# A change to a kernel

A Trainium2 kernel in Tile. Each change is traced through the code before it is run; then its result is given, and at the end why.

## The inputs

From the reference program:

~~~python
D_MODEL = 1024
BATCH = 1
SEQ = 256
DEPTH = 2
GRID_W = 64
CTX_LEN = 256
N_ADA = 9
FFN_DIM = 2816
RMS_EPS = 1e-6
ROPE_THETA = 10000.0
Q_BLOCK = 128
MLA_HEADS = 8
MLA_NOPE = 64
MLA_ROPE = 32
MLA_V = 64
MLA_Q_LORA = 256
MLA_KV_LORA = 128
MLA_SCALE = (MLA_NOPE + MLA_ROPE) ** -0.5
GLA_HEADS = 4
GLA_DK = 64
GLA_DV = 128
GLA_GATE_RANK = 16
GLA_GATE_TEMP = 16.0
GLA_CHUNK = 64
GQA_HEADS = 8
GQA_KV_HEADS = 2
GQA_HEAD_DIM = 64
GQA_SCALE = GQA_HEAD_DIM ** -0.5
HY_WIDTH = 512
HY_ORDER = 2
HY_SHORT = 3
HY_BANDS = 16
HY_EMB = 2 * HY_BANDS + 1
HY_HIDDEN = 64
HY_SIN_FREQ = 1.0
HY_DECAY_TARGET = 1e-2
HY_SHORT_DECAY_PCT = 0.3
HY_LONG_DECAY_PCT = 1.5
HY_FILTER_OUT_STD = 0.01
N_BRANCH = 4
BRANCH_WIDTH = 512
P_IN = sum(IN_SIZES)
kernel_name = "hybrid_parallel_mla_gla_gqa_hyena_dit_block"
~~~

The reference program's inputs, by name, type and shape:

~~~text
x: float32 [1, 256, 1024]
c: float32 [1, 1024]
ctx: float32 [1, 256, 1024]
c_ctx: float32 [1024]
ada_w: float32 [2, 1024, 9216]
ada_b: float32 [2, 9216]
norm_g: float32 [2, 3, 1024]
ffn_w_gate: float32 [2, 2, 1024, 2816]
ffn_w_up: float32 [2, 2, 1024, 2816]
ffn_w_down: float32 [2, 2, 2816, 1024]
w_in: float32 [2, 1024, 8384]
mla_q_norm_g: float32 [2, 256]
mla_w_uq: float32 [2, 256, 768]
mla_kv_norm_g: float32 [2, 128]
mla_w_ukv: float32 [2, 128, 1024]
gla_w_gate: float32 [2, 2, 16, 256]
gla_b_gate: float32 [2, 2, 256]
gla_norm_g: float32 [2, 128]
gqa_q_norm_g: float32 [2, 64]
gqa_k_norm_g: float32 [2, 64]
hy_sconv_w: float32 [2, 3, 1536]
hy_sconv_b: float32 [2, 1536]
hy_filt_w1: float32 [2, 33, 64]
hy_filt_b1: float32 [2, 64]
hy_filt_w2: float32 [2, 64, 64]
hy_filt_b2: float32 [2, 64]
hy_filt_w3: float32 [2, 64, 2048]
hy_filt_bias: float32 [2, 2, 512]
w_branch: float32 [2, 4, 512, 1024]
w_out: float32 [2, 1024, 1024]
final_g: float32 [1024]
~~~

## The kernel

This version passes the check below. Parts that the changes do not touch are left out, as marked.

~~~python
import math
from contextlib import ExitStack
import numpy as np
import concourse.bass as bass
import concourse.tile as tile
from concourse import mybir
F32 = mybir.dt.float32
F32R = mybir.dt.float32r
I32 = mybir.dt.int32
AF = mybir.ActivationFunctionType
ALU = mybir.AluOpType
AX = mybir.AxisListType
PSUM = bass.MemoryType.PSUM
P = 128
D = 1024
KD = 8
L = 256
NT = 512
DEPTH = 2
FFN = 2816
KF = FFN // P
EPS = 1e-6
PAIRS = ((0, 2), (1, 3), (4, 5), (6, 8), (7, 9), (10, 11), (12, 14), (13, 15), (16, 17))
GROUPS = ((0, 8), (8, 16), (16, 22))
VEC = {}
_o = 0
for _n, _w in (("norm_g", DEPTH * 3 * KD), ("ada_b", DEPTH * 72), ("final_g", KD), ("q_g", DEPTH * 2),
               ("kv_g", DEPTH), ("gla_b", DEPTH * 4), ("gla_g", DEPTH), ("sw", DEPTH * 36), ("sb", DEPTH * 12),
               ("hb", DEPTH * 2)):
    VEC[_n] = (_o, _w)
    _o += _w
NVEC = _o
TAB = {}
_o = 0
for _n, _w in (("kcos", 64), ("ksin", 64), ("spec", 2)):
    TAB[_n] = (_o, _w)
    _o += _w
NTAB = _o
SIZES = (256, 128, 32, 256, 256, 512, 32, 512, 512, 128, 128, 1536, 4096)
OFF = np.concatenate([[0], np.cumsum(SIZES)])
(O_CQ, O_CKV, O_KR, O_BQ, O_BK, O_BV, O_LR, O_OG, O_GQ, O_GK, O_GV, O_DP, O_GATE, _) = [int(v) for v in OFF]
AHEAD = 200
FIRST = 2000
NF = 7
SHARE_W = 1
PHASES = {"first": {"fh": 11, "fl": 9, "hp": 8, "aw": 6, "ft": 5},
          "ffn": {"fh": 16, "fl": 10, "aw": 8},
          "mix": {"y": 8, "o": 16, "p": 11, "g": 10},
          "end": {"o": 12},
          "end1": {"mp": 9, "mg": 8, "qp": 9, "qg": 7},
          "end2": {"p": 11, "y": 4, "Yh": 4, "Yl": 4, "lv": 6, "lg": 4}}
SHARE = {"first": {"x": "v"},
         "ffn": {"x": "v"},
         "mix": {k: v for v, ks in (("v", "x hv mv lv"), ("p", "hp hH mp qp lp yh"), ("g", "hg mg qg lg yl"),
                                    ("y", "Yh Yl")) for k in ks.split()},
         "end": {"x": "v", "hv": "v", "mv": "v", "hg": "v", "hp": "p", "hH": "p", "yh": "p"}}
HEAD = 5
TM = ("ck", "vr", "cq", "gq0", "gq1", "bv0", "bv1", "og0", "og1")
MLA_SCALE = 96 ** -0.5
GQA_SCALE = 64 ** -0.5
def axial(dim):
    half = dim // 4
    freqs = (np.float32(10000.0) ** (-np.arange(half, dtype=np.float32) / np.float32(half))).astype(np.float32)
    t = np.arange(L)
    cs, sn = [], []
    for pos in (t // 64, t % 64):
        ang = pos.astype(np.float32)[:, None] * freqs[None, :]
        c, s = np.cos(ang).astype(np.float32), np.sin(ang).astype(np.float32)
        cs += [c, c]
        sn += [-s, s]
    return np.concatenate(cs, 1), np.concatenate(sn, 1)
def swap_cols(dim):
    half = dim // 4
    i = np.arange(dim)
    return np.where(i % (2 * half) < half, i + half, i - half)
def tables():
    T = {}
    tab = np.zeros((P, NTAB), np.float32)
    def put(n, a):
        o, w = TAB[n]
        tab[:, o:o + w] = a.reshape(P, w)
# ... lines 82 to 84 left out
    T["mtab"] = np.concatenate([np.tile(c.T, (4, 1)), np.tile(s.T, (4, 1))], 1)
    c, s = axial(64)
    T["gtab"] = np.stack([c, s]).reshape(2, 2, P, 64).transpose(2, 0, 1, 3).reshape(P, 256)
    sc = np.ones((P, NT), np.float32)
    sc[:64, 0::64] = 0.0
    sc[64:, 63::64] = 0.0
# ... lines 91 to 99 left out
    t = np.arange(L)
    ang = 2 * np.pi * ((t[:, None] * t[None, :]) % 512) / 512
    fre, fim = np.cos(ang), -np.sin(ang)
    ifim = fim.copy()
# ... lines 104 to 107 left out
    f = np.linspace(1e-4, 15, 16, dtype=np.float32)
    fw = w[:, None] * f[None, :]
    T["feat"] = np.concatenate([tl[:, None], np.cos(fw), -np.sin(fw)], -1).T
    dl = np.abs(np.linspace(math.log(1e-2) / 1.5, math.log(1e-2) / 0.3, 512, dtype=np.float32))
    wf = np.exp(-tl[:, None] * dl[None, :]).astype(np.float32)
    T["win"] = wf.reshape(2, P, 512)
    return T
def pack(inp):
    g = {k: np.asarray(v) for k, v in inp.items()}
    A = {}
    A["xT"] = np.concatenate([g["x"][0], g["ctx"][0]], 0).T.reshape(KD, P, NT)
    A["cc"] = np.stack([g["c"][0], g["c_ctx"]], -1).reshape(KD, P, 2).transpose(1, 0, 2)
    aw = g["ada_w"].reshape(DEPTH, KD, P, 18, 512)[:, :, :, np.array(PAIRS)]
    A["ada"] = aw.transpose(0, 3, 1, 2, 4, 5).reshape(DEPTH, 9, KD, P, 1024)
    gu = np.stack([g["ffn_w_gate"], g["ffn_w_up"]], 2)
    A["gu"] = (gu.reshape(DEPTH, 2, 2, KD, P, KF, P).transpose(0, 1, 5, 2, 4, 3, 6)
# ... lines 124 to 127 left out
    def put(n, a):
        o, w = VEC[n]
        v[:, o:o + w] = a.reshape(P, w)
# ... lines 131 to 155 left out
    def tiles(o, n, m=P):
        return (wi[..., o:o + n].reshape(DEPTH, KD, P, n // m, m).transpose(0, 3, 2, 1, 4)
                .reshape(DEPTH, n // m, P, KD * m))
# ... lines 159 to 182 left out
class Net:
    def __init__(self, ctx, tc, A, out):
        self.tc, self.nc, self.A, self.out = tc, tc.nc, A, out
        pool = lambda n, b, **k: ctx.enter_context(tc.tile_pool(name=n, bufs=b, **k))
# ... lines 187 to 202 left out
    def phase(self, name, sub=None):
        self.scopes[1].close()
        if sub is None:
            self.scopes[0].close()
            self.base = dict(self.fixed)
        self.pools = self.base if sub is None else dict(self.base)
        for k, b in PHASES[sub or name].items():
            self.pools[k] = self.scopes[sub is not None].enter_context(
                self.tc.tile_pool(name=f"{sub or name}_{k}", bufs=b, reuse_waits="tile"))
        self.lane = SHARE[name]
    def psa(self, i, name="acc"):
        return self.acc[i].tile([P, 512], F32, tag=f"acc{i}", name=name)
    def pss(self, name="S"):
        return self.sps.tile([P, 512], F32, tag="S", name=name)
    def pst(self, name="T"):
        return self.tps.tile([P, 512], F32, tag="T", name=name)
    def tl(self, kind, name, n=512, dt=F32):
        kind = self.lane.get(kind, kind)
        if kind not in self.pools:
            k = ("lr", "wlg", "scan", "mask", "F", "Bm", "STl", "STc").index(name)
            return self.up.tile([P, n], dt, tag=f"ul{k}", name=name)
        return self.pools[kind].tile([P, n], dt, tag=kind, name=name)
    def pair(self, kind, name, n=512, kind2=None):
        if n <= 256:
            x = self.tl(kind, name, 512, F32R)
            return x[:, :n], x[:, 256:256 + n]
        return self.tl(kind, name, n, F32R), self.tl(kind2 or kind, name, n, F32R)
    def packed(self, kind, name, n, count):
        q = 512 // n
        x = [self.tl(kind, name) for _ in range(count // q)]
        return [x[i // q][:, i % q * n:i % q * n + n] for i in range(count)]
    def t(self, name="t", dt=F32):
        return self.tl("t", name, 512, dt)
    def ld(self, tile, src):
        self.nc.sync.dma_start(out=tile, in_=src)
        return tile
    def first(self):
        return self.tc.high_priority(offset=AHEAD)
    def mm(self, out, l, r, start, stop):
        self.nc.tensor.matmul(out, l, r, start=start, stop=stop)
    def mm3(self, out, w, x, start, stop):
        self.mm(out, w[0], x[0], start, False)
        self.mm(out, w[0], x[1], False, False)
        self.mm(out, w[1], x[0], False, stop)
    def two(self, h, l, src, eng=None):
        self.nc.scalar.copy(h, src)
        (eng or self.nc.vector).tensor_sub(l, src, h)
    def two_scaled(self, h, l, src, sc):
        self.nc.scalar.activation(h, src, AF.Identity, scale=sc)
        self.nc.vector.scalar_tensor_tensor(out=l, in0=src, scalar=sc, in1=h, op0=ALU.mult, op1=ALU.subtract)
    def raw(self, ap, n, rows=P):
        r = self.wr.tile([P, 1024], F32, tag="wr", name="wr")
        self.nc.sync.dma_start(out=r[:rows, :n], in_=ap)
        return r
    def weights(self, ap, n, rows=P, piece=512):
        with self.tc.high_priority(offset=-self.ahead):
            return self.pieces(self.raw(ap, n, rows), n, rows, min(piece, n))
    def pieces(self, r, n, rows, piece):
        parts = []
        for o in range(0, n, piece):
            m = min(piece, n - o)
            h = self.wh.tile([P, 512], F32R, tag="wh", name="wh")
            l = self.wl.tile([P, 512], F32R, tag="wl", name="wl")
            self.piece += 1
            eng = self.nc.gpsimd if self.share and self.piece % self.share == 0 else None
            self.two(h[:rows, :m], l[:rows, :m], r[:rows, o:o + m], eng)
            parts.append((h, l))
        def at(c, m):
            h, l = parts[c // piece]
            c %= piece
            return h[:rows, c:c + m], l[:rows, c:c + m]
        return at
    def tr(self, out, src):
        p = src.shape[0]
        self.nc.tensor.transpose(out, src, self.ident[:p, :p])
    def tiny(self, name, n=16, dt=F32):
        return self.sm.tile([P, 16], dt, tag=name, name=name)[:, :n]
    def rsqrt(self, out, ss, n, scale):
        nc = self.nc
        v, vh, y, a = (self.tiny(x, n) for x in ("rs_v", "rs_vh", "rs_y", "rs_a"))
        i = self.tiny("rs_i", n, I32)
        nc.vector.tensor_scalar(out=v, in0=ss, scalar1=scale, scalar2=EPS, op0=ALU.mult, op1=ALU.add)
        nc.vector.tensor_single_scalar(i, v.bitcast(I32), 1, op=ALU.arith_shift_right)
        nc.vector.tensor_scalar(out=y.bitcast(I32), in0=i, scalar1=-1.0, scalar2=float(0x5f3759df),
                                op0=ALU.mult, op1=ALU.add)
        nc.vector.tensor_scalar_mul(vh, v, -0.5)
        for it in range(3):
            nc.vector.tensor_mul(a, y, y)
            nc.vector.tensor_mul(a, a, vh)
            nc.vector.scalar_tensor_tensor(out=out if it == 2 else y, in0=a, scalar=1.5, in1=y,
                                           op0=ALU.add, op1=ALU.mult)
    def load(self):
        nc, A, c = self.nc, self.A, self.const
        def ld(name, shape, src, dt=F32):
            t = c.tile(shape, dt, name=name)
            nc.sync.dma_start(out=t, in_=src)
            return t
        cc = ld("cc", [P, KD, 2], A["cc"])
        vec = ld("vec", [P, NVEC], A["vec"])
        self.v = {n: vec[:, o:o + w] for n, (o, w) in VEC.items()}
        self.ident = ld("ident", [P, P], A["ident"])
        tab = ld("tab", [P, NTAB], A["tab"])
        self.tab = {n: tab[:, o:o + w] for n, (o, w) in TAB.items()}
        self.ones = c.tile([P, 1], F32, name="ones")
        nc.vector.memset(self.ones, 1.0)
        cs = c.tile([P, KD, 32], F32, name="cs")
        nc.vector.memset(cs, 0.0)
        th = c.tile([P, KD, 2], F32, name="th")
        nc.scalar.activation(th, cc, AF.Tanh, scale=0.5)
        nc.vector.tensor_scalar(out=th, in0=th, scalar1=1.0, scalar2=0.5, op0=ALU.add, op1=ALU.mult)
        nc.vector.tensor_mul(cs[:, :, 0:2], th, cc)
        self.cs = cs
        self.xd = [self.dram.tile([KD, P, NT], F32, name=f"xd{l}") for l in range(DEPTH)]
        self.sp = {}
        self.hs = self.dram.tile([DEPTH, 2, 5, P, 512], F32, name="hs")
    def load_x(self, src, n=NT):
        self.x = []
        for k in range(KD):
            t = self.tl("x", "x")
            self.nc.sync.dma_start(out=t[:, :n], in_=src[k][:, :n])
            self.x.append(t)
    def ada(self, l, i):
        nc = self.nc
        if l not in self.mod:
            self.mod[l] = self.const.tile([P, 72, 2], F32, name=f"mod{l}")
        ps = self.pss("ada")
        n0, n1 = PAIRS[i]
        for k in range(KD):
            src = self.A["ada"][l, i, k]
            w = self.ld(self.tl("aw", "aw", 1024), src)
            w = [w[:, :512], w[:, 512:]]
            for e in range(2):
                r = 32 * (2 * (k % 2) + e)
                self.mm(ps[r:r + 32, :], self.cs[:, k, :], w[e], k < 2, k >= KD - 2)
        ev = self.t("adaev")
        nc.scalar.copy(ev, ps)
        T = self.pst("adaT")
        for q in range(4):
            self.tr(T[:, P * q:P * q + P], ev[:, P * q:P * q + P])
        T5 = T.rearrange("p (q e n z) -> p n q z e", q=4, e=2, n=2)
        w = 4 * (n1 - n0)
        dst = self.mod[l][:, 4 * n0:4 * n0 + 2 * w, :].rearrange("p (n q) s -> p n q s", n=2)
        bias = self.v["ada_b"][:, l * 72 + 4 * n0:l * 72 + 4 * n0 + 2 * w].rearrange("p (n q) -> p n q", n=2)
        r = self.sm.tile([P, 2, 4, 2], F32, tag="adar", name="adar")
        for e in range(2):
            nc.vector.tensor_reduce(out=r[:, e], in_=T5[:, e, :, 0:2, :], axis=AX.X, op=ALU.add)
            nc.vector.tensor_add(dst[:, e, :4, :], r[:, e], bias[:, e, :4].unsqueeze(2).to_broadcast([P, 4, 2]))
    def gain(self, l, i):
        t = self.sm.tile([P, KD, 2], F32, tag="G", name="G")
        g = self.v["norm_g"][:, (l * 3 + i) * KD:(l * 3 + i + 1) * KD]
        sc = self.mod[l][:, (3 * i + 1) * KD:(3 * i + 2) * KD, :]
        self.nc.vector.scalar_tensor_tensor(out=t, in0=sc, scalar=1.0, in1=g.unsqueeze(2).to_broadcast([P, KD, 2]),
                                            op0=ALU.add, op1=ALU.mult)
        return t, self.mod[l][:, 3 * i * KD:(3 * i + 1) * KD, :]
    def gate(self, l, i, f):
        t = self.sm.tile([P, KD, 2], F32, tag="gt", name="gt")
        self.nc.vector.tensor_scalar_mul(t, self.mod[l][:, (3 * i + 2) * KD:(3 * i + 3) * KD, :], f)
        return t
    def norm(self, G, sh, n, spill=None, split=False):
        nc = self.nc
        nt = n // P
        acc = self.t("nacc")
        st = self.pst("st")
        for k in range(KD):
            if spill is not None:
                nc.sync.dma_start(out=spill[k][:, :n], in_=self.x[k][:, :n])
            if k == 0:
                nc.scalar.activation(acc[:, :n], self.x[k][:, :n], AF.Square)
                continue
            sq = self.t("sq")
            nc.scalar.activation(sq[:, :n], self.x[k][:, :n], AF.Square)
            if k < KD - 1:
                nc.gpsimd.tensor_add(acc[:, :n], acc[:, :n], sq[:, :n])
        for src, last in ((acc, False), (sq, True)):
            for t in range(nt):
                self.mm(st[:, t:t + 1], src[:, t * P:t * P + P], self.ones, not last and t == 0, last and t == nt - 1)
        rs = self.tiny("rs", nt)
        self.rsqrt(rs, st[:, :nt], nt, 1.0 / D)
        B = self.pst("B")
        for t in range(nt):
            self.tr(B[:, t * P:t * P + P], rs[:, t:t + 1].to_broadcast([P, P]))
        if sh is None:
            for k in range(KD):
                o = self.t("fo")
                nc.vector.scalar_tensor_tensor(out=o[:, :n], in0=self.x[k][:, :n], scalar=G[:, k:k + 1],
                                               in1=B[:, :n], op0=ALU.mult, op1=ALU.mult)
                nc.sync.dma_start(out=self.out[k], in_=o[:, :n])
            return None
        u = []
        for k in range(KD):
            tmp = self.t("utmp")
            a = self.up.tile([P, 512], F32R, tag=f"uh{k}", name="uh")
            b = self.up.tile([P, 512], F32R, tag=f"ul{k}", name="ul")
            for s in range(n // L):
                c = slice(s * L, s * L + L)
                h, lo = ((a, b)[s][:, :L], (a, b)[s][:, L:]) if split else (a[:, c], b[:, c])
                nc.vector.scalar_tensor_tensor(out=tmp[:, c], in0=self.x[k][:, c], scalar=G[:, k, s:s + 1],
                                               in1=B[:, c], op0=ALU.mult, op1=ALU.mult)
                nc.scalar.activation(h, tmp[:, c], AF.Identity, bias=sh[:, k, s:s + 1], scale=1.0)
                nc.vector.scalar_tensor_tensor(out=lo, in0=tmp[:, c], scalar=sh[:, k, s:s + 1],
                                               in1=h, op0=ALU.add, op1=ALU.subtract)
            u.append((a, b))
        if not split:
            return lambda k, c0, c1: (u[k][0][:, c0:c1], u[k][1][:, c0:c1])
        def at(k, c0, c1):
            x, o = u[k][c0 // L], c0 // L * L
            return x[:, c0 - o:c1 - o], x[:, L + c0 - o:L + c1 - o]
        at.step = L
        return at
    def fm(self, p, w, u, n, m=P):
        q = min(n, getattr(u, "step", n))
        for c in range(0, n, q):
            for k in range(KD):
                self.mm3(p[:m, c:c + q], w(k * m, m), u(k, c, c + q), k == 0, k == KD - 1)
    def tm(self, ap, u, toks):
        ps = [self.psa(0, "tm") for _ in toks[::2]]
        for c in range(2):
            w = self.weights(ap[c], 1024)
            for t in toks:
                for j in range(4):
                    k = 4 * c + j
                    out = ps[t // 2][:, t % 2 * 256:t % 2 * 256 + 256]
                    self.mm3(out, u(k, t * P, t * P + P), w(j * 256, 256),
                             k == 0 and t % 2 == 0, k == KD - 1 and t % 2 == 1)
            if c == 0:
                yield
        return ps
    def ffn(self, l, f, u, n, gt, filler=()):
        nc, A = self.nc, self.A
        filler = list(filler)
        for g0, g1 in GROUPS:
            hs = []
            for j in range(g0, g1):
                ps = []
                for e in range(2):
                    w = self.weights(A["gu"][l, f, j, e], 1024)
                    p = self.psa(e, "gu")
                    self.fm(p, w, u, n)
                    ps.append(p)
                t = self.t("ft")
                nc.scalar.activation(t[:, :n], ps[0][:, :n], AF.Tanh, scale=0.5)
                nc.vector.scalar_tensor_tensor(out=t[:, :n], in0=t[:, :n], scalar=1.0, in1=ps[0][:, :n],
                                               op0=ALU.add, op1=ALU.mult)
                nc.vector.tensor_mul(t[:, :n], t[:, :n], ps[1][:, :n])
                h, lo = self.pair("fh", "hh", n, "fl")
                self.two(h[:, :n], lo[:, :n], t[:, :n])
                hs.append((h, lo))
                for _ in range(2 if j < 8 else 1):
                    if filler:
                        filler.pop(0)()
            if gt.__class__ is tuple:
                gt = self.gate(*gt)
            q = g1 - g0
            for m in range(KD):
                w = self.weights(A["dn"][l, f, m, :, g0 * P:g1 * P], q * P)
                p = self.psa(m % 2, "dn")
                for j in range(q):
                    self.mm3(p[:, :n], w(j * P, P), (hs[j][0][:, :n], hs[j][1][:, :n]),
                             j == 0, j == q - 1)
                self.resid(p, m, n, gt)
    def resid(self, p, m, n, gt):
        for s in range(n // L):
            c = slice(s * L, s * L + L)
            self.nc.vector.scalar_tensor_tensor(out=self.x[m][:, c], in0=p[:, c], scalar=gt[:, m, s:s + 1],
                                                in1=self.x[m][:, c], op0=ALU.mult, op1=ALU.add)
    def spill(self, l, key, i, n=512):
        t = self.tl("m", key)
        return t, lambda: self.nc.sync.dma_start(out=self.sp[l, key][i][:, :n], in_=t[:, :n])
    def prep(self, l, u, nq):
        nc, A = self.nc, self.A
        n = nq * P
        copies = (nc.scalar.copy, nc.vector.tensor_copy)
        for key in TM + ("bq", "bk"):
            self.sp[l, key] = self.dram.tile([2, P, 512], F32, name=f"sp_{key}{l}")
        for i, key in enumerate(TM):
            toks = range(nq if key in ("cq", "gq0", "gq1", "og0", "og1") else 4)
            if key == "og0":
                for kk, m, sc in (("bk", NT, 1.0), ("bq", n, 0.125)):
                    for c in range(2):
                        p = self.psa(0, kk)
                        self.fm(p, self.weights(A["w_" + kk][l, c], 1024), u, m)
                        x, put = self.spill(l, kk, c, m)
                        nc.scalar.activation(x[:, :m], p[:, :m], AF.Copy, scale=sc)
                        put()
                        yield
            ps = yield from self.tm(A["w_tm"][l, i], u, toks)
            for b, p in enumerate(ps):
                x, put = self.spill(l, key, b)
                if key in ("og0", "og1"):
                    nc.scalar.activation(x, p, AF.Tanh, scale=0.5)
                    nc.vector.scalar_tensor_tensor(out=x, in0=x, scalar=1.0, in1=p, op0=ALU.add, op1=ALU.mult)
                else:
                    copies[b % 2](x, p)
                put()
            yield
    def softmax(self, S, nk, scale):
        nc = self.nc
        mx, nb, rs, ri = (self.tiny(x, 1) for x in ("sx_m", "sx_b", "sx_s", "sx_r"))
        nc.vector.reduce_max(out=mx, in_=S[:, :nk], axis=AX.X)
        nc.vector.tensor_scalar_mul(nb, mx, -scale)
        p = self.t("P")
        nc.scalar.activation(p[:, :nk], S[:, :nk], AF.Exp, bias=nb, scale=scale, accum_out=rs)
        nc.vector.reciprocal(ri, rs)
        nc.vector.tensor_scalar_mul(p[:, :nk], p[:, :nk], ri)
        return p
    def attend(self, kind, heads, score, v, scale, s, dst):
# ... lines 509 to 512 left out
        for j in range(2):
            pt = [self.tl(kind, "pt") for _ in range(nkt // 2)]
            for i in range(2):
                S = self.pss("S")
                score(j, 2 * s + i, S[:, :nkt * P], slice(k0 * P, NT))
                p = self.softmax(S, nkt * P, scale)
                T = self.pst("PT")
                for kt in range(nkt):
# ... lines 521 to 526 left out
        O = self.pst("O")
# ... lines 528 to 546 left out
    def mla(self, l, nq, out):
        nc, A = self.nc, self.A
# ... lines 549 to 554 left out
        qtab = self.ld(self.tl("mp", "qtab"), A["mtab"])
        ss = self.tiny("m_ss", 8)
        if nq < 4:
            nc.vector.memset(ss, 1.0)
        for t in range(4):
            j = self.t("junk")
            if t < nq:
                nc.scalar.activation(j[:, :256], cqs[t], AF.Square, scale=1.0 / 16, accum_out=ss[:, t:t + 1])
            nc.scalar.activation(j[:, 256:384], cks[t], AF.Square, scale=1.0 / 16, accum_out=ss[:, 4 + t:5 + t])
        nc.vector.tensor_scalar_mul(ss[:, 4:8], ss[:, 4:8], 2.0)
        rs = self.tiny("m_rs", 8)
        self.rsqrt(rs, ss, 8, 1.0)
        krp = self.tl("mg", "krp")
        for t in range(4):
            if t < nq:
                nc.vector.tensor_scalar_mul(cqs[t], cqs[t], rs[:, t:t + 1])
            nc.scalar.activation(cks[t], cks[t], AF.Copy, scale=rs[:, 4 + t:5 + t])
            kr, o = part("vr", t, 128, 32), krp[:, 96 * t + 64:96 * t + 96]
            nc.gpsimd.memset(krp[:, 96 * t:96 * t + 64], 0.0)
            if t < 2:
                b = self.sm.tile([P, 64], F32, tag="krb", name="krb")
# ... lines 576 to 584 left out
        for k in (2, 3, 0, 1):
            T = self.pst("aT")
            w = n if k < 2 else NT
            for t in range(w // P):
                c = slice(t * P, t * P + P)
# ... lines 590 to 599 left out
            else:
                self.two(kb[0][0][64:96], kb[0][1][64:96], T[64:96])
                for i in (1, 2):
                    for e in range(2):
                        nc.gpsimd.tensor_copy(kb[i][e][64:96], kb[0][e][64:96])
        yield
        w = self.weights(A["w_uv"][l], 512)
# ... lines 607 to 630 left out
        for hp in range(4):
# ... lines 632 to 635 left out
            for j in range(2):
# ... lines 637 to 645 left out
                r = rot[h // 4][32 * (h % 4):32 * (h % 4) + 32]
                nc.gpsimd.tensor_copy(qh[64:96, :L], r[:, :L])
                nc.gpsimd.tensor_copy(ql[64:96, :L], r[:, L:])
                qs.append((qh, ql))
            yield
            def score(j, t, S, keys):
                c = slice(t * P, t * P + P)
                self.mm3(S, (qs[j][0][:96, c], qs[j][1][:96, c]), (ks[j][0][:96, keys], ks[j][1][:96, keys]), True, True)
# ... lines 654 to 659 left out
    def gqa(self, l, nq, out):
        nc, A = self.nc, self.A
# ... lines 662 to 672 left out
        def rope(o, src, e, t, heads):
            w = heads * 64
            o3, s3 = (x.rearrange("p (h d) -> p h d", h=heads) for x in (o, src))
            if t >= 2:
                nc.vector.tensor_mul(o3, s3, gv[:, 128 * e:128 * e + 64].unsqueeze(1).to_broadcast([P, heads, 64]))
                return
            b = self.t("rpb")
            nc.vector.tensor_mul(o3, s3, gt[:, e, 0, t].unsqueeze(1).to_broadcast([P, heads, 64]))
            self.swapmul(b[:, :w], src, gt[:, e, 1, t], heads, 16)
            nc.gpsimd.tensor_add(o, o, b[:, :w])
        def normed(x, heads):
            w = heads * 64
            sq = self.t("gsq")
            nc.scalar.activation(sq[:, :w], x, AF.Square)
            ss, rs = self.tiny("g_ss", heads), self.tiny("g_rs", heads)
            nc.vector.tensor_reduce(out=ss, in_=sq[:, :w].rearrange("p (h d) -> p h d", h=heads), axis=AX.X, op=ALU.add)
            self.rsqrt(rs, ss, heads, 1.0 / 64)
            x3 = x.rearrange("p (h d) -> p h d", h=heads)
            nc.vector.tensor_mul(x3, x3, rs.unsqueeze(2).to_broadcast([P, heads, 64]))
            return x
        gval = [self.ld(self.tl("qp", "gval"), self.sp[l, "vr"][b]) for b in range(2)]
        kr = self.tl("qg", "kr")
        for b in range(2):
            k = self.ld(self.tl("qg", "gk"), self.sp[l, "ck"][b])
            x = self.t("gkn")[:, :256]
            nc.gpsimd.tensor_copy(x.rearrange("p (t d) -> p t d", t=2),
                                  k.rearrange("p (t d) -> p t d", t=2)[:, :, :P])
            normed(x, 4)
# ... lines 701 to 703 left out
        T = self.pst("kT")
# ... lines 705 to 723 left out
        for hp in range(4):
            T = self.pst("qT")
# ... lines 726 to 733 left out
            def score(j, t, S, keys):
                c = slice(t * P, t * P + P)
                self.mm(S, qs[j][:, c], ks[kv][0][:, keys], True, False)
                self.mm(S, qs[j][:, c], ks[kv][1][:, keys], False, True)
            dst = self.pair("o", "oc", n)
# ... lines 739 to 744 left out
    def gla(self, l, nq, out):
        nc, A = self.nc, self.A
# ... lines 747 to 749 left out
        T = pst("lrT")
# ... lines 751 to 763 left out
        FB = [self.tl("lp", "F"), self.tl("lp", "Bm")]
# ... lines 765 to 769 left out
        for h in range(4):
# ... lines 771 to 781 left out
            nc.scalar.activation(a, a, AF.Exp, scale=-1.0)
            nc.scalar.activation(a, a, AF.Ln, bias=1.0)
            nc.vector.tensor_scalar(out=la, in0=pre, scalar1=b, scalar2=0.0, op0=ALU.add, op1=ALU.min)
            nc.vector.tensor_sub(la, la, a)
            bc, dk = a, la
            nc.vector.tensor_tensor_scan(out=bc[:64], data0=sc[:64], data1=la[:64], initial=0.0,
                                         op0=ALU.mult, op1=ALU.add)
            nc.vector.tensor_tensor_scan(out=bc[64:, ::-1], data0=sc[64:, ::-1], data1=la[64:, ::-1], initial=0.0,
                                         op0=ALU.mult, op1=ALU.add)
            b3 = bc.rearrange("p (c t) -> p c t", t=64)
            e1 = self.t("e1")
            eL = self.tiny("eL", 8)
            for e, last in ((0, 63), (1, 0)):
                q = slice(64 * e, 64 * e + 64)
                bl = b3[q, :, last:last + 1]
                nc.vector.tensor_sub(dk[q].rearrange("p (c t) -> p c t", t=64), b3[q], bl.to_broadcast([64, 8, 64]))
                nc.scalar.activation(eL[q], b3[q, :, last], AF.Exp, scale=1.0 / 16)
            nc.scalar.activation(dk, dk, AF.Exp, scale=-1.0 / 16)
            nc.scalar.activation(e1[:, :n], bc[:, :n], AF.Exp, scale=1.0 / 16)
            ki = bc
            nc.scalar.activation(ki[:, :n], bc[:, :n], AF.Exp, scale=-1.0 / 16)
            nc.vector.tensor_mul(qd[:, :n], qd[:, :n], e1[:, :n])
            nc.vector.tensor_mul(ki[:, :n], kd[:, :n], ki[:, :n])
            nc.vector.tensor_mul(kd, kd, dk)
            yield
            for e in range(2):
                X = pss("AT")
# ... lines 809 to 815 left out
            AT = self.tl("lg", "ATs")
            nc.gpsimd.tensor_add(AT[:, :n], FB[0][:, :n], FB[1][:, :n])
            T = pst("keT")
            for t in range(4):
# ... lines 820 to 822 left out
            U = [pss("U0"), pst("U1")]
# ... lines 824 to 827 left out
            ST = [self.tl("lp", "STl"), self.tl("lp", "STc")]
            state = lambda c: ST[c // 4][:, (c % 4) * P:(c % 4) * P + P]
            for q, order in ((slice(0, 64), (4, 5, 6, 7, 0, 1, 2, 3)), (slice(64, 128), (7, 6, 5, 4, 3, 2, 1, 0))):
                if nq == 4:
                    nc.vector.memset(state(order[0])[q], 0.0)
                for i in range(7):
# ... lines 834 to 837 left out
                    else:
                        nc.vector.scalar_tensor_tensor(out=state(d)[q], in0=state(c)[q], scalar=eL[q, c:c + 1], in1=up,
                                                       op0=ALU.mult, op1=ALU.add)
            yield
            O = pst("Og")
            for t in range(nq):
                c = slice(t * P, t * P + P)
                self.mm(O[:, c], AT[:, c], v(t, h), True, False)
                for e in range(2):
                    ch = 2 * t + e
                    self.mm(O[64 * e:64 * e + 64, c], qd[:, ch * 64:ch * 64 + 64], state(ch), False, True)
            z = self.t("z")
            z3 = z[:, :n].rearrange("p (t d) -> p t d", d=P)
            nc.scalar.activation(z[:, :n], O[:, :n], AF.Square)
            ss, rs = self.tiny("l_ss", nq), self.tiny("l_rs", nq)
            nc.vector.tensor_reduce(out=ss, in_=z3, axis=AX.X, op=ALU.add)
            self.rsqrt(rs, ss, nq, 1.0 / P)
            for t in range(nq):
                c = slice(t * P, t * P + P)
                nc.vector.scalar_tensor_tensor(out=z[:, c], in0=O[:, c], scalar=rs[:, t:t + 1],
                                               in1=sg(t, h), op0=ALU.mult, op1=ALU.mult)
            T = pst("obT")
            for t in range(nq):
# ... lines 861 to 865 left out
    def dft(self, n):
        f = []
        for i in range(n):
            r = self.raw(self.A["dft"][i], 512)
            h, l = self.tl("hp", "dfth", 512, F32R), self.tl("hp", "dftl", 512, F32R)
            self.two(h, l, r[:, :512])
            f.append((h, l))
        return f
    def ft(self, name):
        return self.tl("ft", name) if self.early else self.t(name)
    def fps(self, i, name):
        return self.psa(i, name) if self.early else (self.pss, self.pst)[i](name)
    def sin(self, out, ps, b):
        nc = self.nc
        a, k = self.ft("sa"), self.ft("sk")
        A, K = a[:64, :L], k[:64, :L]
        nc.vector.tensor_scalar(out=A, in0=ps, scalar1=b, scalar2=None, op0=ALU.add)
        nc.vector.tensor_scalar(out=K, in0=A, scalar1=float(0.5 / math.pi), scalar2=12582912.0, op0=ALU.mult, op1=ALU.add)
        nc.vector.tensor_scalar(out=K, in0=K, scalar1=-12582912.0, scalar2=None, op0=ALU.add)
        for c in (6.28125, 0.0019350051879882812, 3.0199159819567e-07):
            nc.vector.scalar_tensor_tensor(out=A, in0=K, scalar=-c, in1=A, op0=ALU.mult, op1=ALU.add)
        nc.vector.tensor_scalar(out=A, in0=A, scalar1=3.1415925, scalar2=-3.1415925, op0=ALU.min, op1=ALU.max)
        nc.scalar.activation(out, A, AF.Sin)
    def filters(self):
        nc, A = self.nc, self.A
        F = self.dft(2)
# ... lines 892 to 895 left out
        for l in range(DEPTH):
# ... lines 897 to 908 left out
            for od in range(2):
# ... lines 910 to 913 left out
                for t in range(2):
# ... lines 915 to 924 left out
                    d = self.ft("hdif")
                    nc.gpsimd.tensor_sub(d, f[0], f[1])
                    nc.gpsimd.tensor_add(f[0], f[0], f[1])
                    r = []
                    for x in (f[0], d):
# ... lines 930 to 935 left out
                for m in range(2):
                    for e in range(2):
# ... lines 938 to 941 left out
                        x = self.ft("spx")
                        nc.scalar.activation(x, p, AF.Copy, scale=sp[:, m:m + 1])
                        if m == 0 and e == 1:
                            nc.gpsimd.memset(x[0:1], 0.0)
                        nc.sync.dma_start(out=self.hs[l, od, 2 * m + e], in_=x)
                        if m == 0 and e == 0:
# ... lines 948 to 956 left out
    def hyena(self, l, u, nseq, out):
        nc, A = self.nc, self.A
        n = nseq * L
        def conv(i, z):
            p = self.psa(1, "dp")
            self.fm(p, self.weights(A["w_dp"][l, i], 1024), u, n)
            w = [self.v["sw"][:, l * 36 + j * 12 + i:l * 36 + j * 12 + i + 1] for j in range(3)]
            nc.scalar.activation(z[:, :n], p[:, :n], AF.Identity, scale=w[1],
                                 bias=self.v["sb"][:, l * 12 + i:l * 12 + i + 1])
            z3, p3 = (x[:, :n].rearrange("p (s t) -> p s t", t=L) for x in (z, p))
            nc.vector.scalar_tensor_tensor(out=z3[:, :, 1:], in0=p3[:, :, :L - 1], scalar=w[0], in1=z3[:, :, 1:],
                                           op0=ALU.mult, op1=ALU.add)
            nc.vector.scalar_tensor_tensor(out=z3[:, :, :L - 1], in0=p3[:, :, 1:], scalar=w[2], in1=z3[:, :, :L - 1],
                                           op0=ALU.mult, op1=ALU.add)
        src = self.packed("hv", "hv", n, 4)
        for i in range(4):
            conv(8 + i, src[i])
            yield
        F = self.dft(3)
        for od in range(2):
            zt = []
            for t in range(2 * nseq):
                T = self.pst("zT")
                for c in range(4):
                    self.tr(T[:, c * P:c * P + P], src[c][:, t * P:t * P + P])
                h, lo = self.tl("o", "zth", 512, F32R), self.tl("o", "ztl", 512, F32R)
                self.two(h, lo, T)
                zt.append((h, lo))
            yield
            H = [self.ld(self.tl("hH", "H"), self.hs[l, od, i]) for i in range(5)]
# ... lines 987 to 995 left out
            for s in range(nseq):
                Y = []
                for m in range(2):
# ... lines 999 to 1009 left out
                    nc.vector.tensor_mul(d, pz[1], H[4] if m == 0 else H[2])
                    nc.gpsimd.tensor_sub(a, a, b)
                    nc.gpsimd.tensor_add(c, c, d)
                    for x in (a, c):
                        Y.append(self.pair("Yh", "Y", 512, "Yl"))
# ... lines 1015 to 1032 left out
        out.extend(dst)
    def merge(self, l, b, ob, u, n, first=False, last=None):
        nc, A = self.nc, self.A
        if first:
            self.y = self.packed("y", "y", n, KD)
        for mp in range(4):
            wb = self.weights(A["w_br"][l, b, mp], 1024)
            for e in range(2):
# ... lines 1041 to 1043 left out
                t = self.tl("m", "mt")
                if n == NT:
                    nc.scalar.activation(t[:, :n], pg[:, :n], AF.Tanh, scale=0.5)
                    p = self.psa(1, "br")
                else:
                    p = pg[:, n:]
                for k in range(4):
                    self.mm3(p[:, :n], wb(e * 512 + k * P, P), (ob[k][0][:, :n], ob[k][1][:, :n]), k == 0, k == 3)
                if n < NT:
                    nc.scalar.activation(t[:, :n], pg[:, :n], AF.Tanh, scale=0.5)
                y = self.y[m]
                nc.vector.scalar_tensor_tensor(out=y if first else t[:, :n], in0=t[:, :n], scalar=1.0, in1=p[:, :n],
                                               op0=ALU.add, op1=ALU.mult)
                if not first:
                    nc.vector.tensor_add(y, y, t[:, :n])
                if last is not None:
                    h, lo = self.pair("yh", "yh", n, "yl")
                    self.two(h[:, :n], lo[:, :n], y)
                    last.append((h, lo))
                yield
    def weave(self, chains, fill):
        chains = list(chains)
        more = True
        while chains or more:
            for c in list(chains):
                with self.first():
                    self.ahead = AHEAD
                    if next(c, 0) is not None:
                        chains.remove(c)
                    self.ahead = 0
            more = next(fill, 0) is None
    def mixer(self, l, u, last):
        nseq = 1 if last else 2
        self.phase("end" if last else "mix")
        nq, n = 2 * nseq, nseq * L
        oa, ob, oc, od, y = [], [], [], [], []
        if last:
            self.phase("end", "end1")
            self.share = SHARE_W
            prep = self.prep(l, u, nq)
            for _ in range(2 * HEAD):
                next(prep)
            self.weave([self.mla(l, nq, oa), self.gqa(l, nq, oc)], prep)
            self.phase("end", "end2")
            def merges():
                yield from self.merge(l, 0, oa, u, n, first=True)
                yield from self.merge(l, 2, oc, u, n)
            self.weave([self.hyena(l, u, nseq, od), self.gla(l, nq, ob)], merges())
            for _ in self.merge(l, 3, od, u, n):
                pass
            self.share = 0
        else:
            self.weave([self.hyena(l, u, nseq, od)], self.prep(l, u, nq))
            self.weave([self.mla(l, nq, oa)], self.merge(l, 3, od, u, n, first=True))
            self.weave([self.gqa(l, nq, oc)], self.merge(l, 0, oa, u, n))
            self.weave([self.gla(l, nq, ob)], self.merge(l, 2, oc, u, n))
        for _ in self.merge(l, 1, ob, u, n, last=y):
            pass
        self.load_x(self.xd[l], n)
        gt = self.gate(l, 1, 0.5)
        for m in range(KD):
            w = self.weights(self.A["w_out"][l, m], 1024)
            p = self.psa(m % 2, "wo")
            self.fm(p, w, lambda k, c0, c1: (y[k][0][:, c0:c1], y[k][1][:, c0:c1]), n)
            self.resid(p, m, n, gt)
    def run(self):
        self.load()
        self.phase("first")
        f = self.filters()
        self.early = True
        next(f)
        with self.tc.high_priority(offset=FIRST):
            self.ada(0, 0)
            self.load_x(self.A["xT"])
            self.ada(0, 1)
            u = self.norm(*self.gain(0, 0), NT)
        for _ in range(NF):
            next(f, 0)
        self.early = False
        for l in range(DEPTH):
            last = l == DEPTH - 1
            n = L if last else NT
            self.ada(l, 2)
            later = lambda l, *p: [(lambda i=i: self.ada(l, i)) for i in p]
            fill = []
            if l == 0:
                fill = [lambda: next(f, 0)] * (11 - NF)
            self.ffn(l, 0, u, NT, (l, 0, 0.25), fill + later(l, 3, 4, 6, 7))
            u = self.norm(*self.gain(l, 1), NT, self.xd[l], last)
            self.ada(l, 5)
            self.mixer(l, u, last)
            self.phase("ffn")
            u = self.norm(*self.gain(l, 2), n)
            self.ada(l, 8)
            self.ffn(l, 1, u, n, (l, 2, 0.25), [] if last else later(l + 1, 0, 1))
            if not last:
                u = self.norm(*self.gain(l + 1, 0), NT)
        self.norm(self.v["final_g"], None, L)
def emit(tc, A, out):
    with ExitStack() as ctx:
        Net(ctx, tc, A, out).run()
def kernel(**inputs):
    import concourse.bacc as bacc
    from concourse.bass_utils import run_bass_kernel_spmd
    arrays = pack(inputs)
    nc = bacc.Bacc("TRN2", target_bir_lowering=False, num_devices=1)
    A = {n: nc.dram_tensor(f"in_{n}", a.shape, mybir.dt.from_np(a.dtype), kind="ExternalInput").ap()
         for n, a in arrays.items()}
    out = nc.dram_tensor("out_y", (KD, P, L), F32, kind="ExternalOutput").ap()
    with tile.TileContext(nc, ) as tc:
        emit(tc, A, out)
    r = run_bass_kernel_spmd(nc, [{f"in_{n}": a for n, a in arrays.items()}], core_ids=[0])
    y = r.results[0]["out_y"]
    return np.ascontiguousarray(y.reshape(D, L).T)[None]
~~~

## The check

Each version is built for the chip and then run in the instruction-level simulator with its race detector on. The run must end, and the outputs must be finite and agree with the reference within bounds. A version can fail by a data race, a semaphore race, a deadlock, NaN or inf, wrong values, a read of memory that it has not written, or a refusal by the build. The simulator fills memory that was never written with NaN and refuses most reads of bytes that still belong to an earlier tile. Tile gives a tile its slot at its first write; tiles of one tag take their slots in the order in which the code first writes them, while other ready work may be reordered; a deadlock over slots is found when the kernel is built.

## Change 1, to the kernel above

~~~diff
--- before.py
+++ after.py
@@ -40,8 +40,7 @@
 OFF = np.concatenate([[0], np.cumsum(SIZES)])
 (O_CQ, O_CKV, O_KR, O_BQ, O_BK, O_BV, O_LR, O_OG, O_GQ, O_GK, O_GV, O_DP, O_GATE, _) = [int(v) for v in OFF]
 AHEAD = 200
-FIRST = 2000
-NF = 7
+NF = 2
 SHARE_W = 1
 PHASES = {"first": {"fh": 11, "fl": 9, "hp": 8, "aw": 6, "ft": 5},
           "ffn": {"fh": 16, "fl": 10, "aw": 8},
@@ -279,18 +278,19 @@
         return self.sm.tile([P, 16], dt, tag=name, name=name)[:, :n]
     def rsqrt(self, out, ss, n, scale):
         nc = self.nc
-        v, vh, y, a = (self.tiny(x, n) for x in ("rs_v", "rs_vh", "rs_y", "rs_a"))
-        i = self.tiny("rs_i", n, I32)
+        v, y, a, z = (self.tiny(x, n) for x in ("rs_v", "rs_y", "rs_a", "rs_z"))
+        c = 0.703952253
         nc.vector.tensor_scalar(out=v, in0=ss, scalar1=scale, scalar2=EPS, op0=ALU.mult, op1=ALU.add)
-        nc.vector.tensor_single_scalar(i, v.bitcast(I32), 1, op=ALU.arith_shift_right)
-        nc.vector.tensor_scalar(out=y.bitcast(I32), in0=i, scalar1=-1.0, scalar2=float(0x5f3759df),
+        nc.vector.tensor_scalar(out=y.bitcast(I32), in0=v.bitcast(I32), scalar1=-0.5, scalar2=float(0x5f1ffff9),
                                 op0=ALU.mult, op1=ALU.add)
-        nc.vector.tensor_scalar_mul(vh, v, -0.5)
-        for it in range(3):
-            nc.vector.tensor_mul(a, y, y)
-            nc.vector.tensor_mul(a, a, vh)
-            nc.vector.scalar_tensor_tensor(out=out if it == 2 else y, in0=a, scalar=1.5, in1=y,
-                                           op0=ALU.add, op1=ALU.mult)
+        nc.vector.tensor_mul(a, y, y)
+        nc.vector.tensor_mul(a, a, v)
+        nc.vector.scalar_tensor_tensor(out=y, in0=a, scalar=-2.38924456, in1=y, op0=ALU.add, op1=ALU.mult)
+        nc.vector.tensor_mul(a, y, y)
+        nc.vector.tensor_scalar_mul(z, y, -0.375 * c)
+        nc.vector.scalar_tensor_tensor(out=a, in0=a, scalar=c * c, in1=v, op0=ALU.mult, op1=ALU.mult)
+        nc.vector.scalar_tensor_tensor(out=a, in0=a, scalar=-10.0 / 3.0, in1=a, op0=ALU.add, op1=ALU.mult)
+        nc.vector.scalar_tensor_tensor(out=out, in0=a, scalar=5.0, in1=z, op0=ALU.add, op1=ALU.mult)
     def load(self):
         nc, A, c = self.nc, self.A, self.const
         def ld(name, shape, src, dt=F32):
@@ -358,7 +358,7 @@
         t = self.sm.tile([P, KD, 2], F32, tag="gt", name="gt")
         self.nc.vector.tensor_scalar_mul(t, self.mod[l][:, (3 * i + 2) * KD:(3 * i + 3) * KD, :], f)
         return t
-    def norm(self, G, sh, n, spill=None, split=False):
+    def stats(self, n, spill=None):
         nc = self.nc
         nt = n // P
         acc = self.t("nacc")
@@ -381,6 +381,10 @@
         B = self.pst("B")
         for t in range(nt):
             self.tr(B[:, t * P:t * P + P], rs[:, t:t + 1].to_broadcast([P, P]))
+        return B
+    def norm(self, G, sh, n, spill=None, split=False, B=None):
+        nc = self.nc
+        B = B or self.stats(n, spill)
         if sh is None:
             for k in range(KD):
                 o = self.t("fo")
@@ -390,17 +394,20 @@
             return None
         u = []
         for k in range(KD):
-            tmp = self.t("utmp")
+            xb, y = self.t("xb"), self.t("uy")
+            nc.vector.tensor_mul(xb[:, :n], self.x[k][:, :n], B[:, :n])
             a = self.up.tile([P, 512], F32R, tag=f"uh{k}", name="uh")
             b = self.up.tile([P, 512], F32R, tag=f"ul{k}", name="ul")
             for s in range(n // L):
                 c = slice(s * L, s * L + L)
                 h, lo = ((a, b)[s][:, :L], (a, b)[s][:, L:]) if split else (a[:, c], b[:, c])
-                nc.vector.scalar_tensor_tensor(out=tmp[:, c], in0=self.x[k][:, c], scalar=G[:, k, s:s + 1],
-                                               in1=B[:, c], op0=ALU.mult, op1=ALU.mult)
-                nc.scalar.activation(h, tmp[:, c], AF.Identity, bias=sh[:, k, s:s + 1], scale=1.0)
-                nc.vector.scalar_tensor_tensor(out=lo, in0=tmp[:, c], scalar=sh[:, k, s:s + 1],
-                                               in1=h, op0=ALU.add, op1=ALU.subtract)
+                nc.scalar.activation(h, xb[:, c], AF.Identity, bias=sh[:, k, s:s + 1], scale=G[:, k, s:s + 1])
+                nc.gpsimd.tensor_scalar(out=y[:, c], in0=xb[:, c], scalar1=G[:, k, s:s + 1],
+                                        scalar2=sh[:, k, s:s + 1], op0=ALU.mult, op1=ALU.add)
+                if split:
+                    nc.vector.tensor_sub(lo, y[:, c], h)
+            if not split:
+                nc.vector.tensor_sub(b[:, :n], y[:, :n], a[:, :n])
             u.append((a, b))
         if not split:
             return lambda k, c0, c1: (u[k][0][:, c0:c1], u[k][1][:, c0:c1])
@@ -1112,11 +1119,11 @@
         f = self.filters()
         self.early = True
         next(f)
-        with self.tc.high_priority(offset=FIRST):
-            self.ada(0, 0)
-            self.load_x(self.A["xT"])
-            self.ada(0, 1)
-            u = self.norm(*self.gain(0, 0), NT)
+        self.load_x(self.A["xT"])
+        self.ada(0, 0)
+        B = self.stats(NT)
+        self.ada(0, 1)
+        u = self.norm(*self.gain(0, 0), NT, B=B)
         for _ in range(NF):
             next(f, 0)
         self.early = False
@@ -1127,6 +1134,7 @@
             later = lambda l, *p: [(lambda i=i: self.ada(l, i)) for i in p]
             fill = []
             if l == 0:
+                f = self.filters()
                 fill = [lambda: next(f, 0)] * (11 - NF)
             self.ffn(l, 0, u, NT, (l, 0, 0.25), fill + later(l, 3, 4, 6, 7))
             u = self.norm(*self.gain(l, 1), NT, self.xd[l], last)
~~~

### Trace

1. The diff, hunk by hunk.
 - Constants: `FIRST` goes, `NF` becomes 2.
 - `rsqrt`: tags `rs_vh` and `rs_i` go, `rs_z` arrives; new seed and polynomial, all on `[P, n]` SBUF tiles.
 - `norm` is split: `stats` returns `B`, a PSUM tile of tag `T`; `norm` takes `B=None`.
 - `norm` body: tiles `xb` and `uy` of kind `t`; a GpSimd `tensor_scalar`; a Vector subtraction into `uh`/`ul` tiles.
 - `run`, start: `load_x`, `ada(0, 0)`, `stats`, `ada(0, 1)`, `norm`, without the raised priority.
 - `run`, loop: `f = self.filters()` before the fill list at `l == 0`.

2. `FIRST` was used only in the removed `with` line, so no name is left dangling. `NF` is read in `for _ in range(NF)` and in `(11 - NF)`.

3. `rsqrt` by algebra. The seed is `-0.5 * bits + 0x5f1ffff9`, computed in fp32 and written back as int32; the rounding of a 30-bit number costs some tens of units in the last place of the seed only. The next three lines give y' = (v*y*y - 2.38924456)*y, which is minus the refined root divided by c. Then a = y'*y', `z = -0.375*c*y'` = 0.375*r with r the refined root. The line with `scalar=c * c` gives w = c*c*y'*y'*v = r*r*v. The next gives (w - 10/3)*w, and the last (w*w - 10w/3 + 5)*0.375*r = r*(15 - 10w + 3w*w)/8. That is the third-order correction for the inverse root, and at w = 1 the factor is 8/8. The signs agree: y' is negative, z positive. An error of about 1e-3 after the first refinement falls to the fp32 level. In-place use of `a` is element by element at the same address.

4. Is every tiny tile written before it is read? `v` by the first op, `y` by the seed, `a` by `tensor_mul(a, y, y)`, `z` by `tensor_scalar_mul`. All are. Two tags leave and one of the same size arrives, so the space shrinks.

5. `stats` at NT: nt = 4, `acc` and `sq` as before, `st` and `B` from tag `T`. `B = B or self.stats(n, spill)`: every other call passes no `B` and gets the statistics with its `spill`. The one given call has a tile object; its truth value is not shown, and no printed line makes it false.

6. Does holding `B` over `ada(0, 1)` deadlock? `ada` asks for `self.pst("adaT")`, first written after `B`. `B` is read last in `norm`, which needs `gain(0, 0)`, which reads `mod[0]` columns 0 to 15, and columns 4 to 7 and 12 to 15 come from `PAIRS[1]` = (1, 3). With one `T` slot there would be a cycle: adaT waits for B, B for norm, norm for adaT. With two slots adaT takes the other one. The slot count stands in `__init__`, which is left out, so this remains possible and cannot be decided.

7. The new `norm` body. `tensor_mul(xb, x, B)` on Vector has one PSUM and one SBUF input, which is legal. The ACTIVATE computes G*xb + sh, the form scale*in + bias. The GpSimd op reads `xb`, `G` and `sh`, all SBUF, and writes `y` in SBUF; GpSimd never touches `B`. For s = 0 and s = 1, columns 0 to 255 and 256 to 511 of `y` are written. Not split: `b[:, :n] = y - a`, with n = 512 or 256, covering exactly what the ACTIVATEs wrote. Split, s = 1: h is `b[:, :256]`, lo is `b[:, 256:]`, and `y[:, 256:512]` is the matching piece. Values differ from the old by rounding only, and lo absorbs the rounding of h.

8. Cross-engine order on `xb`, `y`, `a` and `b`: all are pool tiles written through tracked instructions, so the waits come from the framework. Each k takes two `t` tiles, both dead at the end of that k, so no slot is held in a circle.

9. `run` order: `load_x` fills `self.x` before `stats`; `stats` reads it; `ada(0, 0)` and `ada(0, 1)` both come before `gain(0, 0)`. Pair 0 gives chunks 0 and 2, pair 1 chunks 1 and 3: all 16 columns are written.

10. Now the generator. Before the change one generator gets `next(f)`, then 7 steps, then `11 - 7` = 4 in the fill: 12 advances. After the change, were the same generator kept, 1 + 2 + 9 = 12 as well. But `f = self.filters()` rebinds `f` to a fresh generator before the fill. The lambda looks up `f` when called, so all 9 filler calls advance the fresh one from its beginning. The old one stopped after 3 advances and is dropped.

11. Do the 9 calls all run? At group 0, j = 0 to 7 pop two each, 16 pops, against 9 + 4 = 13 entries. They run, and no later line advances `f`. So the fresh generator ends 3 advances short of the 12 that the former schedule gave.

12. What lies in the missing part? `filters` loops `for l in range(DEPTH)`, then `for od in range(2)`, then `for m in range(2)` and `for e in range(2)`, storing `self.hs[l, od, 2 * m + e]`. The tail is l = 1, od = 1. The dropped generator's 3 advances lie at the head, over which the fresh one passes again, so they cannot cover the tail. The yield lines are left out; that the constant 11 is exact is inferred from 1 + 7 + 4 in the old code and 1 + 2 + 9 in the new, both giving 12.

13. Who reads the tail? `hyena` with l = 1, od = 1: `H = [self.ld(..., self.hs[l, od, i]) for i in range(5)]`. `hs` is a DRAM tile whose only shown writer is `filters`. With the last three advances absent, at least some of `hs[1, 1, 0..4]` has no writer on any schedule, and the load for `H` reads never-written bytes, NaN-filled.

14. Does the restart do other harm? The fresh `self.dft(2)` takes 4 `hp` tiles of 8; the older 4 have no further readers. The second writing of the head of `hs` has the same values and is ordered by the tracking. `self.early` is False there, so scratch comes from `t` and PSUM from `S`/`T`, as the former last four steps did.

15. Weighing. The arithmetic and the norm rewrite close. The held `B` is a possible deadlock resting on an unseen slot count. The short generator is schedule-independent: layer 1's second filter spectra are loaded unwritten. The forecast is a read of memory never written, with NaN in the output as the nearest other name for the same fault.

Verdict before the run: it reads memory that it has not written, or goes out of bounds (chance of passing: 6 in 100).

### Result

The version produced NaN or inf.

~~~text
NonfiniteError: hs_114 has 65536 nan elements, 100%
~~~

## Trying a fix

Steps 10 to 13 found it: `hs_114` names the DRAM tile `hs`, and 65536 = 128 * 512 is one plane `hs[l, od, i]`, wholly unwritten. Nine filler calls on a restarted generator miss the tail; keeping the old generator gives 1 + 2 + 9 = 12 advances.

~~~diff
--- before.py
+++ after.py
@@ -1135,5 +1135,4 @@
             fill = []
             if l == 0:
-                f = self.filters()
                 fill = [lambda: next(f, 0)] * (11 - NF)
             self.ffn(l, 0, u, NT, (l, 0, 0.25), fill + later(l, 3, 4, 6, 7))
~~~

The nine calls now resume after the first three advances, so the schedule again has 12, the nine all within the first FFN group's 16 pops. The new risk is slots: five more filter steps than in the passing kernel run beside live `fh` and `fl` tiles (11 and 9 slots), and their left-out lines may share tags with the FFN. At most five pairs from the FFN are held by the last step, which leaves room. A held `B` remains a smaller doubt. Chance of passing: 88 in 100.

The patched version passed the check.

The pass confirms that one generator, advanced 1 + 2 + 9 = 12 times, stores what `hyena` loads. It also shows that the slots suffice, where the forecast guessed at left-out lines; the version was not run on a chip. The patch cures the fault and gives up only the restart. Twelve fill entries for the fresh generator would fit the 16 pops exactly, 12 + 4, but repeat three advances; that is untested.

## Why change 1 failed

The rule comes from Python and the code: a lambda looks up `f` when it is called, and a generator created again repeats its head, so advances spent on the dropped one do not count towards the tail. Before the change a single `f` took every advance. A chip would be harmed too, because nothing computes the missing spectrum and the convolution would use whatever DRAM holds.

The trace in hindsight. The cause was reached. The closing forecast worded it as a read of memory never written and kept NaN as the other name for the fault; the check reported the NaN. Steps 10 to 13 decided it. The 16 pops against 13 entries in step 11 recount correctly. Step 12 rested on left-out yields when it inferred that 12 advances are needed; the runs support that 9 are too few and that 12 on one generator suffice. Step 6 left a possible deadlock over `B` open, and step 5 the truth value of the tile in `B or self.stats(n, spill)`. The patched version keeps both and passed, so neither makes it fail. The pass does not show the truth value itself: were the tile false, `norm` would only compute the same statistics again.

To carry over. When a change creates a generator again under a name that deferred lambdas look up, count the advances each object receives and check that one object gets the whole number its last stores need.
